# Two transformer layers with top-k attention, memory attention and windowed pooling

A Trainium2 kernel in raw Bass, and a series of changes to it. Each change is traced through the code, then its result is given.

Each layer runs a feed-forward block, a mixer and a second feed-forward block over tokens held in SBUF, with weights streamed through a ring of four slots that the scalar engine rounds into `w_hi` and GpSimd completes into `w_lo`. The mixer's attention is a software pipeline over 48 units (four query tiles of eight heads and four memory heads): the tensor engine forms logits, the vector engine masks them and takes the maximum, the scalar engine exponentiates, and LAG units later the probabilities are transposed, copied out of PSUM and multiplied by the values. The eight PSUM banks are shared: logits rotate over three, transposes use `bank[2]` and `bank[3]`, value products use `bank[5]` and `bank[6]`, and `bank[7]` serves the spread row sums and the pooling matmuls. As banks fall free at the end of the units, `fill` starts the output projection in them. Counting semaphores order the engines, with most targets offset by the layer index.

## The inputs

The reference program's inputs, by name, type and shape:

~~~text
x: float32 [1, 512, 1024]
mem: float32 [1, 256, 1024]
ffn1_norm: float32 [2, 1024]
ffn1_gate: float32 [2, 1024, 2816]
ffn1_up: float32 [2, 1024, 2816]
ffn1_down: float32 [2, 2816, 1024]
mix_norm: float32 [2, 1024]
mem_norm: float32 [2, 1024]
w_in: float32 [2, 1024, 2372]
q_norm: float32 [2, 64]
k_norm: float32 [2, 64]
w_pool: float32 [2, 4, 64, 64]
pool_scale: float32 [2, 256]
w_mem_kv: float32 [2, 1024, 512]
mq_norm: float32 [2, 64]
mk_norm: float32 [2, 64]
w_out: float32 [2, 1024, 1024]
ffn2_norm: float32 [2, 1024]
ffn2_gate: float32 [2, 1024, 2816]
ffn2_up: float32 [2, 1024, 2816]
ffn2_down: float32 [2, 2816, 1024]
~~~

## The kernel

This version passes the check below. Parts that the changes do not touch are left out, as marked.

~~~python
import concourse.bass as bass
from concourse import mybir
P = 128
D = 1024
T = 512
LAYERS = 2
HD = 64
HEADS = 8
IDX_HEADS = 4
MEM_HEADS = 4
MEM = 256
FF = 2816
TOPK = min(256, T // 4)
WINDOWS = (2, 4, 8, 16)
EPS = 1e-6
DC = D // P
TT = T // P
MT = MEM // P
FC = FF // P
SLOT = DC * P
RING = 4
MIX_SLOTS = (("iq", 2), ("ik", 1), ("iw", 1), ("av", 4), ("aq", 4), ("ak", 4), ("mq", 2), ("pu", 2),
             ("mk", 2), ("mv", 2), ("out", 8))
FFN_SLOTS = 2 * FC + FC
MIX_BASE = {}
# ... lines 26 to 29 left out
FFN_BASE = (0, _at)
SLOTS = _at + FFN_SLOTS
assert SLOTS % RING == 0
G_FFN1, G_MIX, G_FFN2, G_MEM = 0, DC, 2 * DC, 3 * DC
G_Q, G_K, G_MQ, G_MK, G_POOL = (4 * DC + i for i in range(5))
PARAMS = 4 * DC + 4 + 2
ZT = HEADS // 2 * 2 + MEM_HEADS // 2
NORMED = ZT + MEM_HEADS // 2
Z_ROWS = 2 * ZT
MK_ROW = 32
MK_ROWS = 2 * (NORMED - ZT)
NROW = MK_ROW + MK_ROWS
C_ID = 0
C_ONES = C_ID + P
C_BLOCK = C_ONES + P
C_CAUSAL = C_BLOCK + P
C_SEL = C_CAUSAL + T
C_SEL_MK = C_SEL + ZT * Z_ROWS
C_INV = C_SEL_MK + (NORMED - ZT) * MK_ROWS
C_INVW = C_INV + 2 * 16
C_EPS = C_INVW + 2
CONSTS = C_EPS + 1
X_PARTS = 4
NEG = -1e30
TAKEN = -3e38
ROUNDS = TOPK // 8
FIRST_ROUNDS = ROUNDS - ZT
UNITS_PER_TILE = HEADS + MEM_HEADS
UNITS = TT * UNITS_PER_TILE
POOL_UNITS = (28, 31)
LAG = 3
OUT_ROUND_UNITS = (9, 11, 21, 23)
OUT_ORDER = [4, 5, 0, 1, 2, 3, 6, 7]
FILL = {UNITS - 1: 0, UNITS: 1, UNITS + 1: 4, UNITS + LAG - 1: 2, UNITS + LAG: 3}
ORDER = [0, 1, 2, 3, 4, 5, 6, 7, 8, 9, "mk"]
NORM_ORDER = [0, 4, 1, 5, 2, 6, 3, 7, 8, 9, 10, 11]
NORM_EARLY = 8
POOL_CHAIN = 14
ROUND_CHAIN = 2 * (TT - 1)
DVE_CHAIN = 104
def build(nc, x_t, mem_t, weights, pool_w, params, consts, spreads, out):
    f32, f32r = mybir.dt.float32, mybir.dt.float32r
    ALU, ACT = mybir.AluOpType, mybir.ActivationFunctionType
    ds = bass.ds
    base = -(-nc.sbuf_base // 64) * 64
    tile_b = T * 4
    def place(name, cols, at, dt=f32, parts=P):
        return nc.alloc_sbuf_tensor_at(name, [parts, cols], dt, offset=at)
    cursor = [base]
    def new(name, cols, dt=f32, parts=P):
        at = cursor[0]
        cursor[0] += -(-cols * 4 // 64) * 64
        return place(name, cols, at, dt, parts)
    x = new("x", DC * T)
    h_at = cursor[0]
    h_hi = new("h_hi", DC * T, f32r)
    h_lo = new("h_lo", DC * T, f32r)
    raw = new("raw", RING * SLOT)
    w_hi = new("w_hi", RING * SLOT, f32r)
    w_lo = new("w_lo", RING * SLOT, f32r)
    a_hi_at = cursor[0]
    a_hi = new("a_hi", FC * T, f32r)
    a_lo_at = cursor[0]
    a_lo = new("a_lo", FC * T, f32r)
# ... lines 94 to 141 left out
    bank = [nc.alloc_psum_tensor(f"bank{i}", [P, 512], f32) for i in range(8)]
    logit_bank = [bank[0], bank[1], bank[4]]
    def chunk(t, j, n=T, size=None):
        return t[:, j * n:j * n + (size or n)]
    def con(at, n=1, parts=P):
        return const[0:parts, at:at + n]
    def sem(name):
        return nc.alloc_semaphore(name)
# ... lines 150 to 224 left out
    ACC = 7
    ACC_BASE = (0, FC * ACC, FC * ACC + 8 * ACC)
    ACC_LAYER = ACC * (2 * FC + 8)
    def unit(n):
        s, h = divmod(n, UNITS_PER_TILE)
        i = TT - 1 - s
        is_mem = h >= HEADS
        return i, (h - HEADS if is_mem else h), is_mem, (MT if is_mem else i + 1)
    def group_end(g):
        s, is_mem = divmod(g, 2)
        return s * UNITS_PER_TILE + (UNITS_PER_TILE if is_mem else HEADS)
    group_after = {group_end(g): g for g in range(2 * TT)}
    def y_bank(g):
        return bank[6 if g % 2 else 5]
    def spread_bank(k):
        return bank[k % 3 if k < NORM_EARLY else (7, 6)[k % 2]]
    def query_tile(g):
        return TT - 1 - g // 2
    passed = sem("passed")
    def wait_apart(eng, s, value):
        eng.wait_ge(s, value)
        eng.sem_inc(passed, 1)
    def on_vector(n):
        return n % 2 == 1
    def group_start(g):
        return group_end(g) - (MEM_HEADS if g % 2 else HEADS)
    def copy_pt(eng, copy, l, n):
        blocks = unit(n)[3]
        eng.wait_ge(ptp_done, l * UNITS + (n + 1))
        if n >= 2:
            eng.wait_ge(pv_done, l * UNITS + (n - 1))
        copy(pt[n % 2][:, 0:blocks * P], bank[2 + n % 2][:, 0:blocks * P])\
            .then_inc(pt_ready[n % 2], 1)
    def head_rms(j):
        return (slice(0, Z_ROWS), T) if j < ZT else (slice(MK_ROW, NROW), MEM)
    with nc.Block() as block:
        @block.sync
        def _(sp):
            def load(n, pos, first=False):
                if not first:
                    sp.wait_ge(w_ready, n + (1 - RING))
                src = weights[ds(n, 1), :, :].rearrange("a p n -> (a p) n")
                sp.dma_start(raw[:, pos * SLOT:(pos + 1) * SLOT], src).then_inc(w_loaded[pos], 16)
# ... lines 268 to 287 left out
        def _(pool):
            G = nc.gpsimd
            steps = [0]
            def rest(l, n):
                pos = n[1] % RING
                s = slice(pos * SLOT, (pos + 1) * SLOT)
                pool.wait_ge(w_hi_done, l * SLOTS + n[0] + (n[1] + 1))
                G.tensor_tensor(out=w_lo[:, s], in0=raw[:, s], in1=w_hi[:, s].bitcast(f32),
                                op=ALU.subtract).then_inc(w_ready, 1)
            def step(l, ins):
                steps[0] += 1
                ins.then_inc(pool_chain, 1)
                pool.wait_ge(pool_chain, l * POOL_CHAIN + steps[0])
# ... lines 301 to 304 left out
                    def shifted_sum(p0, dst, src, by):
                        G.tensor_tensor(out=dst[p0:P, by:T], in0=src[p0:P, by:T],
                                        in1=src[p0:P, 0:T - by], op=ALU.add)
                        step(l, G.tensor_copy(dst[p0:P, 0:by], src[p0:P, 0:by]))
# ... lines 309 to 325 left out
            with pool.Fori(0, LAYERS) as l:
# ... lines 327 to 331 left out
                for k, j in enumerate(NORM_ORDER):
                    t = chunk(z, j) if j < ZT else chunk(mk, j - ZT, MEM)
                    pool.wait_ge(zhi_ready, l * NORMED + (k + 1))
                    G.tensor_tensor(out=zn_lo[j], in0=t, in1=zn_hi[j].bitcast(f32),
                                    op=ALU.subtract).then_inc(zlo_ready, 1)
# ... lines 337 to 345 left out
        def _(pe):
            def mm(out_, lhsT, rhs, start=True, stop=True):
                return nc.tensor.matmul(out_, lhsT, rhs, start=start, stop=stop, skip_group_check=True)
            def passes(out_, w, act, start, stop):
                (whi, wlo), (ahi, alo) = w, act
                mm(out_, whi, ahi, start, False)
                mm(out_, whi, alo, False, False)
                return mm(out_, wlo, ahi, False, stop)
            def weight(pos, at, n=P):
                s = slice(pos * SLOT + at, pos * SLOT + at + n)
                return w_hi[:, s], w_lo[:, s]
            def pair(hi, lo, at, n=T):
                return hi[:, at:at + n], lo[:, at:at + n]
            def project_first(l, ph, n):
                for i in range(2):
                    pe.wait_ge(w_ready, l * SLOTS + (n + i + 1))
                    for part in range(2):
                        for k in range(DC):
                            if i == 0 and part == 0:
                                pe.wait_ge(hi_ready, (l * 3 + ph) * DC + (k + 1))
                            mm(bank[i][:, :], weight((n + i) % RING, k * P)[part], chunk(h_hi, k),
                               part == 0 and k == 0, False)
                for i in range(2):
                    for k in range(DC):
                        if i == 0:
                            pe.wait_ge(lo_ready, (l * 3 + ph) * DC + (k + 1))
                        last = mm(bank[i][:, :], weight((n + i) % RING, k * P)[0], chunk(h_lo, k),
                                  False, k == DC - 1)
                    last.then_inc(slot_done, 1)
            def project(l, n, to, hi, lo, width=T):
                pe.wait_ge(w_ready, l * SLOTS + (n + 1))
                for k in range(DC):
                    last = passes(to, weight(n % RING, k * P), pair(hi, lo, k * width, width),
                                  k == 0, k == DC - 1)
                last.then_inc(slot_done, 1)
            def token_sums(l, ph):
                pe.wait_ge(consts_loaded, 16)
                pe.wait_ge(ssq_ready, l * 3 + (ph + 1))
                mm(bank[4][:, :], con(C_ONES, P), chunk(sq, 0)).then_inc(sum_done, 1)
            def accumulate(pos, hi, lo, start, stop, banks=range(DC), at=0):
                for i, j in enumerate(banks):
# ... lines 387 to 391 left out
            def ffn(l, e):
                ph, ffn_at = 2 * e, FFN_BASE[e]
                def gate_up(f, half):
                    n = ffn_at + 2 * half
                    pe.wait_ge(gu_free, (l * 2 + e) * FC + (f + (half + 1)))
                    at = l * SLOTS + ffn_at + f * 2 + 2 * half
                    for up in range(2):
                        pos = (n + up) % RING
                        pe.wait_ge(w_ready, at + (up + 1))
                        for k in range(DC):
                            last = passes(bank[2 * half + up][:, :], weight(pos, k * P),
                                          pair(h_hi, h_lo, k * T), k == 0, k == DC - 1)
                        last.then_inc(slot_done, 1)
                pe.wait_ge(gu_free, (l * 2 + e) * FC + 1)
                project_first(l, ph, ffn_at)
                token_sums(l, ph)
                gate_up(0, 1)
                with pe.Fori(1, FC // 2) as i:
                    gate_up(i * 2, 0)
                    gate_up(i * 2, 1)
                down_at = ffn_at + 2 * FC
                def down(f, off, start=False, stop=False, **part):
                    at = l * SLOTS + down_at + f + off
                    pe.wait_ge(w_ready, at + 1)
                    pe.wait_ge(a_lo_ready, (l * 2 + e) * FC + (f + (off + 1)))
                    fo = f * T + off * T
                    pos = (down_at + off + (f if isinstance(f, int) else 0)) % RING
                    accumulate(pos, a_hi[:, ds(fo, T)], a_lo[:, ds(fo, T)], start, stop, **part)
                pe.wait_ge(rms_ready, l * 3 + (ph + 1))
                down(0, 0, start=True, banks=range(4, DC))
                pe.wait_ge(gu_free, (l * 2 + e) * FC + (FC + 2))
                down(0, 0, start=True, banks=range(4), at=4)
                down(0, 1)
                with pe.Fori(0, (FC - 2) // RING - 1) as i:
                    for off in range(RING):
                        down(i * RING, 2 + off)
                for off in range(RING):
                    down(FC - RING, off, stop=off == RING - 1)
            def mix(l):
                def at(name, i=0):
                    return MIX_BASE[name] + i
                def heads_sum(j):
                    pe.wait_ge(zsq_ready, l * (ZT + 1) + (j + 1))
                    if ORDER[j] == "mk":
                        for i in range(2):
                            last = mm(bank[6][MK_ROW:NROW, 0:MEM],
                                      con(C_SEL_MK + i * MK_ROWS, MK_ROWS),
                                      t1[:, (j % 2) * T + i * MEM:(j % 2) * T + (i + 1) * MEM],
                                      i == 0, i == 1)
                    else:
                        last = mm(bank[6][0:Z_ROWS, :], con(C_SEL + ORDER[j] * Z_ROWS, Z_ROWS),
                                  chunk(t1, j % 2), j == 0, j == ZT - 1)
                    last.then_inc(zsum_done, 1)
# ... lines 445 to 516 left out
                def spread_rms(k):
                    j = NORM_ORDER[k]
                    if k == 0:
                        pe.wait_ge(spread_ready, l + 1)
                        pe.wait_ge(hr_lo_ready, l * 2 + 1)
                    if k < 3:
                        pe.wait_ge(proj_ready, l * 17 + (13 + k))
                    elif k < NORM_EARLY:
                        pe.wait_ge(zn_ready, l * NORMED + (k - 2))
                    elif k == NORM_EARLY:
                        pe.wait_ge(mcols_ready, l + 1)
                    elif k == NORM_EARLY + 1:
                        pe.wait_ge(hrms_ready, (l + 1) * 2)
                    else:
                        pe.wait_ge(zn_ready, l * NORMED + (k - 1))
                    if j == ZT:
                        pe.wait_ge(hr_lo_ready, l * 2 + 2)
                    rows, n = head_rms(j)
                    to = spread_bank(k)[:, 0:n]
                    mm(to, spread[rows, j * P:(j + 1) * P], hr_hi[rows, 0:n], True, False)
                    mm(to, spread[rows, j * P:(j + 1) * P], hr_lo[rows, 0:n], False, True)\
                        .then_inc(spread_done, 1)
# ... lines 539 to 547 left out
                spread_rms(6)
                pe.wait_ge(w_ready, l * SLOTS + (at("mv") + 2))
                for i in range(MT):
                    for k in range(DC):
                        s, q = divmod(k, 4)
                        last = passes(bank[5][:, i * MEM:(i + 1) * MEM],
                                      pair(m_hi, m_lo, k * MEM + i * P, P),
                                      weight(at("mv", s) % RING, q * MEM, MEM), k == 0, k == DC - 1)
                        if i == MT - 1 and q == 3:
                            last.then_inc(slot_done, 1)
                    if i == 0:
                        spread_rms(7)
                        heads_sum(10)
                pools_after = max(g for n, g in group_after.items() if n + 2 < POOL_UNITS[0])
                def pool_map(i):
                    pe.wait_ge(pool_w_loaded, (l + 1) * 16)
                    pe.wait_ge(pooled_ready, l * 2 + (i + 1))
                    if i == 0:
                        pe.wait_ge(rt_ready, l * 2 * TT + (pools_after + 1))
                    else:
                        pe.wait_ge(ypool_lo, l * 2 + 1)
                    mm(bank[7][:, :], chunk(wpool, i, P),
                       chunk(u, i)).then_inc(pool_done, 1)
                pe.wait_ge(zn_ready, l * NORMED + NORM_EARLY)
                pe.wait_ge(proj_ready, (l + 1) * 17)
                def out_chunk(k, banks=range(DC), done=0):
                    n, c = at("out", k), OUT_ORDER[k]
                    if done < ACC:
                        pe.wait_ge(w_ready, l * SLOTS + (n + 1))
                    accumulate(n % RING, chunk(y_hi, c), chunk(y_lo, c), k == 0, k == DC - 1,
                               banks, done)
                def fill(b):
                    if b == 0:
                        pe.wait_ge(ypool_lo, (l + 1) * 2)
                    if b in (0, 1, 4):
                        pe.wait_ge(lm_ready, l * UNITS + (UNITS - 2 + (0, 1, 4).index(b)))
                    else:
                        pe.wait_ge(pt_ready[b % 2], (l + 1) * (UNITS // 2))
                    at_fill = list(FILL.values()).index(b)
                    out_chunk(0, [b], at_fill)
                    out_chunk(1, [b], at_fill)
                def logits(n):
                    i, h, is_mem, blocks = unit(n)
                    if n >= 3:
                        pe.wait_ge(lm_ready, l * UNITS + (n - 2))
                    p0, j = HD * (h % 2), h // 2
                    qt, kt = (8 + j, 10 + j) if is_mem else (j, 4 + j)
                    if i == TT - 1:
                        pe.wait_ge(zlo_ready, l * NORMED + (NORM_ORDER.index(kt) + 1))
                    q = [t[qt][p0:p0 + HD, i * P:(i + 1) * P] for t in (zn_hi, zn_lo)]
                    k = [t[kt][p0:p0 + HD, 0:blocks * P] for t in (zn_hi, zn_lo)]
                    passes(logit_bank[n % 3][:, 0:blocks * P], q, k, True, True)\
                        .then_inc(logit_done, 1)
                def transpose_p(n):
                    i, h, is_mem, blocks = unit(n)
                    pe.wait_ge(p_ready, l * UNITS + (n + 1))
                    if n >= 2:
                        pe.wait_ge(pt_ready[n % 2], l * (UNITS // 2) + n // 2)
                    for b in range(blocks):
                        last = nc.tensor.transpose(bank[2 + n % 2][:, b * P:(b + 1) * P],
                                                   prob[n % 4][:, b * P:(b + 1) * P], con(C_ID, P))
                    last.then_inc(ptp_done, 1)
                def times_v(n):
                    i, h, is_mem, blocks = unit(n)
                    pe.wait_ge(pt_ready[n % 2], l * (UNITS // 2) + (n // 2 + 1))
                    g = 2 * (TT - 1 - i) + is_mem
                    if h == 0 and g >= 2:
                        pe.wait_ge(y_ready, l * 2 * TT + (g - 1))
                    if n == 0:
                        pe.wait_ge(mv_ready, (l + 1) * MT)
                    if g == 1 and h == 0:
                        pe.wait_ge(zn_ready, (l + 1) * NORMED)
                    p0, j = HD * (h % 2), h // 2
                    for b in range(blocks):
                        val = mv[:, b * MEM + h * HD:b * MEM + (h + 1) * HD] if is_mem else \
                            v[:, b * T + h * HD:b * T + (h + 1) * HD]
                        last = mm(y_bank(g)[p0:p0 + HD, j * P:(j + 1) * P], val,
                                  pt[n % 2][:, b * P:(b + 1) * P], b == 0, b == blocks - 1)
                    last.then_inc(pv_done, 1)
                def spread_sums(g):
                    pe.wait_ge(rinv_ready, l * 2 * TT + (g + 1))
                    if g >= 1:
                        pe.wait_ge(rt_ready, l * 2 * TT + g)
                    if g > pools_after:
                        pe.wait_ge(ypool_lo, (l + 1) * 2)
                    for at_n in range(group_start(g), group_end(g)):
                        j, h = divmod(at_n - group_start(g), 2)
                        last = mm(bank[7][h * HD:(h + 1) * HD, j * P:(j + 1) * P],
                                  rinv[:, at_n:at_n + 1].broadcast_to([P, HD]), con(C_ID, P))
                    last.then_inc(rt_done, 1)
                for n in range(UNITS + LAG + 1):
                    if n in POOL_UNITS:
                        pool_map(POOL_UNITS.index(n))
                    if n < UNITS:
                        logits(n)
                    if NORM_EARLY + n < NORMED:
                        spread_rms(NORM_EARLY + n)
                    if n - 2 in group_after:
                        spread_sums(group_after[n - 2])
                    if 0 <= n - LAG < UNITS:
                        transpose_p(n - LAG)
                    if n in FILL:
                        fill(FILL[n])
                    if 0 <= n - LAG - 1 < UNITS:
                        times_v(n - LAG - 1)
                pe.wait_ge(yt_lo, l * 2 * TT + (2 * TT - 1))
                out_chunk(0, [5], len(FILL))
                out_chunk(1, [5], len(FILL))
                free = list(FILL.values()) + [5]
                out_chunk(2, free)
                pe.wait_ge(yt_lo, (l + 1) * 2 * TT)
                for k in range(3):
                    out_chunk(k, [6, 7], len(free))
                for k in range(3, DC):
                    out_chunk(k)
# ... lines 663 to 666 left out
                ffn(l, 1)
        @block.scalar
        def _(act):
            def prepare(l, ph, gain, last_slot):
                for j in range(DC):
                    act.wait_ge(x_new, (l * 3 + ph) * DC + (j + 1))
                    nc.scalar.activation(chunk(h_hi, j), chunk(x, j), ACT.Copy,
                                         scale=par[:, ds(l * PARAMS + (gain + j), 1)])\
                        .then_inc(hi_ready, 1)
                if ph == 0:
                    for n in range(2 - RING, -1):
                        round_ahead(l, n)
                round_ahead(l, last_slot)
                for half in range(2):
                    s = slice(half * 4 * T, (half + 1) * 4 * T)
                    nc.scalar.activation(sq[:, s], x[:, s], ACT.Square).then_inc(sq_ready, 1)
            def root(l, ph):
                act.wait_ge(consts_loaded, 16)
                act.wait_ge(sum_done, l * 3 + (ph + 1))
                nc.scalar.activation(r[:, :], bank[4][:, :], ACT.Sqrt, bias=con(C_EPS),
                                     scale=1.0 / D).then_inc(rms_ready, 1)
            def round_ahead(l, n, off=0):
                pos = (n + RING) % RING
                s = slice(pos * SLOT, (pos + 1) * SLOT)
                act.wait_ge(slot_done, l * SLOTS + off + (n + RING + 1))
                act.wait_ge(w_loaded[pos], 16 * (SLOTS // RING) * l + off * (16 // RING)
                            + 16 * ((n + RING) // RING + 1))
                nc.scalar.activation(w_hi[:, s], raw[:, s], ACT.Copy).then_inc(w_hi_done, 1)
            def ffn(l, e):
                at = FFN_BASE[e]
                prepare(l, 2 * e, (G_FFN1, G_FFN2)[e], at - 1)
                root(l, 2 * e)
                with act.Fori(0, FC // 2) as i:
                    f = i * 2
                    for half in range(2):
                        done = (l * 2 + e) * FC + f + (half + 1)
                        g = chunk(t1, half)
                        round_ahead(l, at + 2 * half, f * 2)
                        act.wait_ge(gate_ready, done)
                        nc.scalar.activation(g, g, ACT.Silu).then_inc(silu_ready, 1)
                        round_ahead(l, at + 2 * half + 1, f * 2)
                        act.wait_ge(prod_ready, done)
                        nc.scalar.activation(a_hi[:, ds(f * T + half * T, T)], chunk(t2, half),
                                             ACT.Copy).then_inc(a_hi_ready, 1)
                down = at + 2 * FC
                with act.Fori(0, (FC - 1) // RING) as i:
                    for off in range(RING):
                        round_ahead(l, down + off, i * RING)
                if e == 0:
                    for n in range((FC - 1) // RING * RING, FC - 1):
                        round_ahead(l, down + n)
            def mix(l):
                prepare(l, 1, G_MIX, MIX_BASE["iq"] - 1)
                round_ahead(l, MIX_BASE["iq"])
                act.dma_start(mem[:, :], mem_t[:, :]).then_inc(mem_loaded, 16)
                act.dma_start(wpool[:, :], pool_w[ds(l, 1), :, :].rearrange("a p n -> (a p) n"))\
                    .then_inc(pool_w_loaded, 16)
                act.dma_start(spread_in[:, :], spreads[:, :]).then_inc(spread_loaded, 16)
                round_ahead(l, MIX_BASE["iq"] + 1)
                root(l, 1)
# ... lines 727 to 732 left out
                round_ahead(l, MIX_BASE["ik"])
                nc.scalar.activation(sq[:, 0:DC * MEM], mem[:, :], ACT.Square).then_inc(msq_ready, 1)
                for j in range(3):
                    act.wait_ge(proj_ready, l * 17 + (j + 1))
# ... lines 737 to 762 left out
                def squares(j):
                    act.wait_ge(proj_ready, l * 17 + (5 + j if j < ZT else 17))
                    if j >= 2:
                        act.wait_ge(zsum_done, l * (ZT + 1) + (j - 1))
                    src = mk[:, :] if ORDER[j] == "mk" else chunk(z, ORDER[j])
                    nc.scalar.activation(chunk(t1, j % 2), src, ACT.Square).then_inc(zsq_ready, 1)
                def split_hi(k):
                    j = NORM_ORDER[k]
                    act.wait_ge(zn_ready, l * NORMED + (k + 1))
                    t = chunk(z, j) if j < ZT else chunk(mk, j - ZT, MEM)
                    nc.scalar.activation(zn_hi[j], t, ACT.Copy).then_inc(zhi_ready, 1)
                def head_root(stage):
                    rows, n = head_rms(stage * ZT)
                    act.wait_ge(zsum_done, l * (ZT + 1) + (ZT + stage))
                    nc.scalar.activation(hrms[rows, 0:n], bank[6][rows, 0:n], ACT.Sqrt,
                                         bias=const[rows, C_EPS:C_EPS + 1],
                                         scale=1.0 / HD).then_inc(hrms_ready, 1)
                def head_hi(stage):
                    rows, n = head_rms(stage * ZT)
                    act.wait_ge(hinv_ready, l * 2 + (stage + 1))
                    nc.scalar.activation(hr_hi[rows, 0:n], hrms[rows, 0:n], ACT.Copy)\
                        .then_inc(hr_hi_ready, 1)
# ... lines 785 to 796 left out
                head_root(1)
                act.wait_ge(slot_done, l * SLOTS + (RING + MIX_BASE["mv"] + 2))
                act.wait_ge(mcols_ready, l + 1)
                for i in range(MT):
                    nc.scalar.activation(chunk(mv, i, MEM), chunk(bank[5], i, MEM), ACT.Copy,
                                         scale=rmem_col[:, i:i + 1]).then_inc(mv_ready, 1)
                head_hi(1)
                def pool_hi(i):
                    act.wait_ge(pool_done, l * 2 + (i + 1))
                    nc.scalar.activation(chunk(y_hi, 4 + i), bank[7][:, :], ACT.Copy,
                                         scale=par[:, ds(l * PARAMS + (G_POOL + i), 1)])\
                        .then_inc(ypool_hi, 1)
                def act_copy(to, src):
                    return nc.scalar.activation(to, src, ACT.Copy)
                def exps(n):
                    i, h, is_mem, blocks = unit(n)
                    act.wait_ge(lm_ready, l * UNITS + (n + 1))
                    if n >= 4:
                        act.wait_ge(ptp_done, l * UNITS + (n - 3))
                    nc.scalar.activation(prob[n % 4][:, 0:blocks * P], chunk(t2, n % 2, T, blocks * P),
                                         ACT.Exp, bias=negmax[:, n:n + 1], scale=-1.0,
                                         accum_out=rowsum[:, n:n + 1]).then_inc(p_ready, 1)
                def copy_rt(g):
                    act.wait_ge(rt_done, l * 2 * TT + (g + 1))
                    if g >= 1:
                        act.wait_ge(y_ready, l * 2 * TT + g)
                    c = (group_end(g) - group_start(g)) // 2 * P
                    nc.scalar.activation(rt[:, 0:c], bank[7][:, 0:c], ACT.Copy).then_inc(rt_ready, 1)
                def split_y(g):
                    i, is_mem = query_tile(g), g % 2
                    n = 2 if is_mem else 4
                    y = y_hi[:, (6 if is_mem else 0) * T:(8 if is_mem else 4) * T]
                    act.wait_ge(y_ready, l * 2 * TT + (g + 1))
                    nc.scalar.activation(y.rearrange("p (c t) -> p c t", t=T)[:, :, i * P:(i + 1) * P],
                                         yt[:, 0:n * P].rearrange("p (c t) -> p c t", t=P),
                                         ACT.Copy).then_inc(yt_hi, 1)
                for n in range(UNITS + LAG + 2):
                    if 0 <= n - LAG < UNITS and not on_vector(n - LAG):
                        copy_pt(act, act_copy, l, n - LAG)
                    if n < UNITS:
                        exps(n)
                    if NORM_EARLY + n < NORMED:
                        split_hi(NORM_EARLY + n)
                    if n in OUT_ROUND_UNITS:
                        round_ahead(l, MIX_BASE["out"] - RING + OUT_ROUND_UNITS.index(n))
                    if n - 1 in POOL_UNITS:
                        pool_hi(POOL_UNITS.index(n - 1))
                    if n - 2 in group_after:
                        copy_rt(group_after[n - 2])
                    if n - LAG - 1 in group_after:
                        split_y(group_after[n - LAG - 1])
                for k in range(DC - 1):
                    round_ahead(l, MIX_BASE["out"] + k)
            act.wait_ge(params_loaded, 16)
            round_ahead(0, -RING)
            round_ahead(0, 1 - RING)
            with act.Fori(0, LAYERS) as l:
                ffn(l, 0)
                mix(l)
                ffn(l, 1)
        @block.vector
        def _(dve):
            V = nc.vector
            links = [0]
            def link(l, ins):
                links[0] += 1
                ins.then_inc(dve_chain, 1)
                dve.wait_ge(dve_chain, l * DVE_CHAIN + links[0])
            def prepare(l, ph, gain):
                for j in range(DC):
                    dve.wait_ge(hi_ready, (l * 3 + ph) * DC + (j + 1))
                    V.scalar_tensor_tensor(out=chunk(h_lo, j), in0=chunk(x, j),
                                           scalar=par[:, ds(l * PARAMS + (gain + j), 1)],
                                           in1=chunk(h_hi, j).bitcast(f32), op0=ALU.mult,
                                           op1=ALU.subtract).then_inc(lo_ready, 1)
                dve.wait_ge(sq_ready, (l * 3 + ph) * 2 + 2)
                for half in (4 * T, 2 * T):
                    link(l, V.tensor_tensor(out=sq[:, 0:half], in0=sq[:, 0:half],
                                            in1=sq[:, half:2 * half], op=ALU.add))
                V.tensor_tensor(out=sq[:, 0:T], in0=sq[:, 0:T], in1=sq[:, T:2 * T],
                                op=ALU.add).then_inc(ssq_ready, 1)
            def invert(l, ph):
                dve.wait_ge(rms_ready, l * 3 + (ph + 1))
                V.reciprocal(r[:, :], r[:, :]).then_inc(r_ready, 1)
                wait_apart(dve, r_ready, l * 3 + (ph + 1))
            def update(l, ph, acc_at, slot_at, scale):
                for j in range(DC):
                    if j < ACC:
# ... lines 885 to 890 left out
            def ffn(l, e):
                ph = 2 * e
                prepare(l, ph, (G_FFN1, G_FFN2)[e])
                invert(l, ph)
                with dve.Fori(0, FC // 2) as i:
                    f = i * 2
                    for half in range(2):
                        done = (l * 2 + e) * FC + f + (half + 1)
                        slot = l * SLOTS + f * 2 + (RING + FFN_BASE[e] + 2 * half)
                        g, h = chunk(t1, half), chunk(t2, half)
                        dve.wait_ge(slot_done, slot + 1)
                        V.tensor_tensor(out=g, in0=bank[2 * half][:, :], in1=r[:, :],
                                        op=ALU.mult).then_inc(gate_ready, 1)
                        dve.wait_ge(slot_done, slot + 2)
                        V.tensor_tensor(out=h, in0=bank[2 * half + 1][:, :], in1=r[:, :],
                                        op=ALU.mult).then_inc(gu_free, 1)
                        dve.wait_ge(gu_free, done + 2)
                        dve.wait_ge(silu_ready, done)
                        V.tensor_tensor(out=h, in0=g, in1=h, op=ALU.mult).then_inc(prod_ready, 1)
                        dve.wait_ge(a_hi_ready, done)
                        V.tensor_tensor(out=a_lo[:, ds(f * T + half * T, T)], in0=h,
                                        in1=a_hi[:, ds(f * T + half * T, T)].bitcast(f32),
                                        op=ALU.subtract).then_inc(a_lo_ready, 1)
                update(l, ph, ACC_BASE[2 * e] + ACC * (FC - 1), FFN_BASE[e] + FFN_SLOTS, 0.5)
            def mix(l):
                prepare(l, 1, G_MIX)
                invert(l, 1)
                def evacuate(j, slot, out_, in_, rr):
                    dve.wait_ge(slot_done, l * SLOTS + (RING + slot + 1))
                    V.tensor_tensor(out=out_, in0=in_, in1=rr, op=ALU.mult).then_inc(proj_ready, 1)
# ... lines 921 to 981 left out
                def head_inverse(stage):
                    rows, n = head_rms(stage * ZT)
                    dve.wait_ge(hrms_ready, l * 2 + (stage + 1))
                    V.reciprocal(hrms[rows, 0:n], hrms[rows, 0:n]).then_inc(hinv_ready, 1)
# ... lines 986 to 991 left out
                def normalise(k):
                    j = NORM_ORDER[k]
                    gain = ([G_Q] * 4 + [G_K] * 4 + [G_MQ] * 2 + [G_MK] * 2)[j]
                    dve.wait_ge(spread_done, l * NORMED + (k + 1))
                    t = chunk(z, j) if j < ZT else chunk(mk, j - ZT, MEM)
                    V.scalar_tensor_tensor(out=t, in0=t, scalar=par[:, ds(l * PARAMS + gain, 1)],
# ... lines 998 to 1005 left out
                for k in range(5):
                    normalise(k)
                dve.wait_ge(slot_done, l * SLOTS + (RING + MIX_BASE["mk"] + 2))
                dve.wait_ge(rmem_ready, l + 1)
                for i in range(2):
                    last = V.tensor_tensor(out=chunk(mk, i, MEM), in0=chunk(bank[4], i, MEM),
                                           in1=rmem[:, :], op=ALU.mult)
                last.then_inc(proj_ready, 1)
                for k in range(5, NORM_EARLY):
                    normalise(k)
                head_inverse(1)
                head_lo(1)
                dve.wait_ge(bias_ready, l + 1)
                def pool_lo(i):
                    dve.wait_ge(ypool_hi, l * 2 + (i + 1))
                    V.scalar_tensor_tensor(out=chunk(y_lo, 4 + i), in0=bank[7][:, :],
                                           scalar=par[:, ds(l * PARAMS + (G_POOL + i), 1)],
                                           in1=chunk(y_hi, 4 + i).bitcast(f32), op0=ALU.mult,
                                           op1=ALU.subtract).then_inc(ypool_lo, 1)
                def mask_and_max(n):
                    i, h, is_mem, blocks = unit(n)
                    if is_mem:
                        bias = con(C_CAUSAL, MEM)
                    elif i == 0:
                        bias = con(C_CAUSAL + T - P, P)
                    else:
                        bias = score[:, score_at[i]:score_at[i] + blocks * P]
                    if n >= 2:
                        dve.wait_ge(p_ready, l * UNITS + (n - 1))
                    wait_apart(dve, logit_done, l * UNITS + (n + 1))
                    V.tensor_tensor_reduce(out=chunk(t2, n % 2, T, blocks * P),
                                           in0=logit_bank[n % 3][:, 0:blocks * P], in1=bias,
                                           scale=-HD ** -0.5, scalar=-TAKEN, op0=ALU.add, op1=ALU.min,
                                           accum_out=negmax[:, n:n + 1]).then_inc(lm_ready, 1)
                def invert_sums(g):
                    units = slice(group_start(g), group_end(g))
                    dve.wait_ge(p_ready, l * UNITS + group_end(g))
                    V.reciprocal(rinv[:, units], rowsum[:, units]).then_inc(rinv_ready, 1)
                def over_sums(g):
                    dve.wait_ge(pv_done, l * UNITS + group_end(g))
                    dve.wait_ge(rt_ready, l * 2 * TT + (g + 1))
                    if g >= 1:
                        dve.wait_ge(yt_lo, l * 2 * TT + g)
                    c = (group_end(g) - group_start(g)) // 2 * P
                    V.tensor_tensor(out=yt[:, 0:c], in0=y_bank(g)[:, 0:c], in1=rt[:, 0:c],
                                    op=ALU.mult).then_inc(y_ready, 1)
                def split_y(g):
                    i, is_mem = query_tile(g), g % 2
                    n = 2 if is_mem else 4
                    lo, hi = (t[:, (6 if is_mem else 0) * T:(8 if is_mem else 4) * T]
                              .rearrange("p (c t) -> p c t", t=T)[:, :, i * P:(i + 1) * P]
                              for t in (y_lo, y_hi))
                    dve.wait_ge(yt_hi, l * 2 * TT + (g + 1))
                    V.tensor_tensor(out=lo, in0=yt[:, 0:n * P].rearrange("p (c t) -> p c t", t=P),
                                    in1=hi.bitcast(f32), op=ALU.subtract).then_inc(yt_lo, 1)
                for n in range(UNITS + LAG + 3):
                    if n < UNITS:
                        mask_and_max(n)
                    if 0 <= n - LAG < UNITS and on_vector(n - LAG):
                        copy_pt(dve, V.tensor_copy, l, n - LAG)
                    if n in group_after:
                        invert_sums(group_after[n])
                    if n - LAG - 1 in group_after:
                        over_sums(group_after[n - LAG - 1])
                    if NORM_EARLY + n < NORMED:
                        normalise(NORM_EARLY + n)
                    if n - 1 in POOL_UNITS:
                        pool_lo(POOL_UNITS.index(n - 1))
                    if n - LAG - 2 in group_after:
# ... lines 1075 to 1083 left out
                mix(l)
                ffn(l, 1)
            assert links[0] == DVE_CHAIN, links[0]
def _constants():
    import numpy as np
    c = np.zeros((P, CONSTS), np.float32)
    p = np.arange(P)
    c[:, C_ID:C_ID + P] = np.eye(P)
    c[:, C_ONES:C_ONES + P] = 1
    c[:, C_BLOCK:C_BLOCK + P] = p[:, None] // HD == p[None, :] // HD
    c[:, C_CAUSAL + T - P:C_CAUSAL + T] = np.where(p[None, :] <= p[:, None], 0, NEG)
    for half in range(2):
        for j in range(ZT):
            c[half * HD:(half + 1) * HD, C_SEL + j * Z_ROWS + 2 * j + half] = 1
        for i in range(NORMED - ZT):
            c[half * HD:(half + 1) * HD, C_SEL_MK + i * MK_ROWS + 2 * i + half] = 1
    for i in range(2):
        for half in range(2):
            w = WINDOWS[2 * i + half]
# ... lines 1103 to 1114 left out
def _by_output(w, n):
    return w.reshape(DC, P, n, P).transpose(2, 1, 0, 3).reshape(n, P, SLOT)
def _weight_stream(a, l):
    import numpy as np
    def ffn(gate, up, down):
        gu = np.stack([_by_output(gate, FC), _by_output(up, FC)], 1).reshape(2 * FC, P, SLOT)
        return [gu, down.reshape(FC, P, SLOT)]
    def by_tokens(w, chunks):
        return w.reshape(DC // chunks, chunks, P, -1).transpose(0, 2, 1, 3).reshape(-1, P, SLOT)
# ... lines 1124 to 1135 left out
def kernel(**inputs):
# ... lines 1137 to 1140 left out
    def transposed(m):
        return m.reshape(-1, DC, P).transpose(2, 1, 0).reshape(P, -1)
# ... lines 1143 to 1165 left out
    for name, v in data.items():
        arrays[name] = np.ascontiguousarray(v)
        args.append(nc.dram_tensor(name, arrays[name].shape, mybir.dt.from_np(arrays[name].dtype),
                                   kind="ExternalInput").ap())
    out = nc.dram_tensor("out_t", (P, DC * T), mybir.dt.float32, kind="ExternalOutput").ap()
# ... lines 1171 to 1175 left out
~~~

## The check

Each version is built for the chip and then run in the instruction-level simulator with its race detector on. The run must end, and the outputs must be finite and agree with the reference within bounds. A version can fail by a data race (a PSUM bank conflict among them), a semaphore race, a deadlock, NaN or inf, wrong values, a read of memory that it has not written, or a refusal by the build. The simulator fills memory that was never written with NaN and refuses most reads of bytes that still belong to an earlier tile.

## Change 1, to the kernel above

~~~diff
--- before.py
+++ after.py
@@ -56,7 +56,7 @@
 FIRST_ROUNDS = ROUNDS - ZT
 UNITS_PER_TILE = HEADS + MEM_HEADS
 UNITS = TT * UNITS_PER_TILE
-POOL_UNITS = (28, 31)
+POOL_UNITS = (28, 30)
 LAG = 3
 OUT_ROUND_UNITS = (9, 11, 21, 23)
 OUT_ORDER = [4, 5, 0, 1, 2, 3, 6, 7]
@@ -565,8 +565,8 @@
                     if i == 0:
                         pe.wait_ge(rt_ready, l * 2 * TT + (pools_after + 1))
                     else:
-                        pe.wait_ge(ypool_lo, l * 2 + 1)
-                    mm(bank[7][:, :], chunk(wpool, i, P),
+                        pe.wait_ge(y_ready, l * 2 * TT + (pools_after + 1))
+                    mm(bank[7 - i][:, :], chunk(wpool, i, P),
                        chunk(u, i)).then_inc(pool_done, 1)
                 pe.wait_ge(zn_ready, l * NORMED + NORM_EARLY)
                 pe.wait_ge(proj_ready, (l + 1) * 17)
@@ -629,7 +629,7 @@
                     if g >= 1:
                         pe.wait_ge(rt_ready, l * 2 * TT + g)
                     if g > pools_after:
-                        pe.wait_ge(ypool_lo, (l + 1) * 2)
+                        pe.wait_ge(ypool_lo, l * 2 + 1)
                     for at_n in range(group_start(g), group_end(g)):
                         j, h = divmod(at_n - group_start(g), 2)
                         last = mm(bank[7][h * HD:(h + 1) * HD, j * P:(j + 1) * P],
@@ -803,7 +803,7 @@
                 head_hi(1)
                 def pool_hi(i):
                     act.wait_ge(pool_done, l * 2 + (i + 1))
-                    nc.scalar.activation(chunk(y_hi, 4 + i), bank[7][:, :], ACT.Copy,
+                    nc.scalar.activation(chunk(y_hi, 4 + i), bank[7 - i][:, :], ACT.Copy,
                                          scale=par[:, ds(l * PARAMS + (G_POOL + i), 1)])\
                         .then_inc(ypool_hi, 1)
                 def act_copy(to, src):
@@ -1018,7 +1018,7 @@
                 dve.wait_ge(bias_ready, l + 1)
                 def pool_lo(i):
                     dve.wait_ge(ypool_hi, l * 2 + (i + 1))
-                    V.scalar_tensor_tensor(out=chunk(y_lo, 4 + i), in0=bank[7][:, :],
+                    V.scalar_tensor_tensor(out=chunk(y_lo, 4 + i), in0=bank[7 - i][:, :],
                                            scalar=par[:, ds(l * PARAMS + (G_POOL + i), 1)],
                                            in1=chunk(y_hi, 4 + i).bitcast(f32), op0=ALU.mult,
                                            op1=ALU.subtract).then_inc(ypool_lo, 1)
~~~

The change moves the second pooling matmul to unit 30 and into bank[6], read there by pool_hi and pool_lo, and lets spread_sums wait for the first ypool_lo only. Two things are to be checked: whether times_v writes bank[6] again only after pool_lo(1) has read it, and whether y_ready at pools_after + 1 means that over_sums has finished with bank[6] before pool_map(1) writes it.

Groups end at units 8, 12, 20, 24, 32, 36, 44 and 48, so `pools_after` is 3. `y_bank` gives `bank[6]` to odd groups: group 3 is units 20 to 23 and group 5 is units 32 to 35. times_v(32) runs in turn 36, behind times_v(31), which waits for the layer's sixteenth count of `pt_ready[1]`. That count is copy_pt(31), issued by the vector engine in turn 34, while pool_lo(1) stands in its turn 31. The Trainium skill (PSUM — Partial Sum Buffer) gives VectorE's queue as strict FIFO, so pool_lo(1) has read first, and it waits for pool_hi(1) through `ypool_hi`.

Each over_sums raises `y_ready` once, eight a layer, and the fourth is over_sums(3), the last reader of group 3's `bank[6]`. pool_map(1), in turn 30, waits for that count. over_sums(3) is in vector turn 28 and needs only tensor work up to turn 28, so the wait is met.

`bank[7]` now holds the first pooling product alone, so one `ypool_lo` suffices for spread_sums(4).

Verdict: it passes the check.

Result: the version passed the check.

## Change 2, on top of change 1

~~~diff
--- before.py
+++ after.py
@@ -613,6 +613,8 @@
                     g = 2 * (TT - 1 - i) + is_mem
                     if h == 0 and g >= 2:
                         pe.wait_ge(y_ready, l * 2 * TT + (g - 1))
+                    if h == 0 and g > pools_after and is_mem:
+                        pe.wait_ge(ypool_lo, (l + 1) * 2)
                     if n == 0:
                         pe.wait_ge(mv_ready, (l + 1) * MT)
                     if g == 1 and h == 0:
@@ -629,7 +631,7 @@
                     if g >= 1:
                         pe.wait_ge(rt_ready, l * 2 * TT + g)
                     if g > pools_after:
-                        pe.wait_ge(ypool_lo, l * 2 + 1)
+                        pe.wait_ge(ypool_lo, (l + 1) * 2)
                     for at_n in range(group_start(g), group_end(g)):
                         j, h = divmod(at_n - group_start(g), 2)
                         last = mm(bank[7][h * HD:(h + 1) * HD, j * P:(j + 1) * P],
~~~

The change adds a wait for both ypool_lo increments before times_v starts a later memory group, and makes spread_sums wait for both as well. Two things are to be checked: whether the new condition in times_v covers the first write to bank[6] after pool_map(1), and whether pool_hi(1) and pool_lo(1) can always finish without anything the tensor engine issues behind these waits.

In times_v, `y_bank(g)` is `bank[6]` for odd g. Group 3 ends at unit 24, before pool_map(1) in turn 30; group 4 writes `bank[5]`; group 5 opens at unit 32, in turn 36. There h is 0, g is 5, above `pools_after` = 3, and is_mem is true, so the added wait stands in front of the first rewrite of `bank[6]`. Its target `(l + 1) * 2` is both pool_lo counts of the layer, and pool_lo(1) itself waits for `ypool_hi` at l * 2 + 2. Both readers are therefore finished.

The earlier of the two waits is spread_sums(4), in tensor turn 34. pool_hi(1) is in scalar turn 31, behind copy_pt(28) and exps(31); these need transpose_p(28) of tensor turn 31, times_v(26) of turn 30, and logits(31) through mask_and_max(31). pool_lo(1) is in vector turn 31, behind mask_and_max(31). pool_map(1) was issued in turn 30. Everything needed comes from tensor turns up to 31, so neither wait can hold back its own source.

Verdict: it passes the check.

Result: the version passed the check.

## Change 3, to the kernel above

~~~diff
--- before.py
+++ after.py
@@ -57,10 +57,10 @@
 UNITS_PER_TILE = HEADS + MEM_HEADS
 UNITS = TT * UNITS_PER_TILE
 POOL_UNITS = (28, 31)
-LAG = 3
+LAG = 2
 OUT_ROUND_UNITS = (9, 11, 21, 23)
 OUT_ORDER = [4, 5, 0, 1, 2, 3, 6, 7]
-FILL = {UNITS - 1: 0, UNITS: 1, UNITS + 1: 4, UNITS + LAG - 1: 2, UNITS + LAG: 3}
+FILL = {UNITS - 1: 0, UNITS: 1, UNITS + 1: 4, UNITS + 2: 2, UNITS + 3: 3}
 ORDER = [0, 1, 2, 3, 4, 5, 6, 7, 8, 9, "mk"]
 NORM_ORDER = [0, 4, 1, 5, 2, 6, 3, 7, 8, 9, 10, 11]
 NORM_EARLY = 8
~~~

The change lowers LAG to 2, so transposes, copies and times_v follow logits one unit sooner, and writes the last two FILL keys as UNITS + 2 and UNITS + 3. Two things are to be checked: whether the waits still order every reuse of pt, prob, bank[2] and bank[3], and whether every key of FILL is reached by the tensor engine's loop over range(UNITS + LAG + 1).

The reuse waits count units. copy_pt(n) waits for `pv_done` at n - 1, so times_v(n - 2) has left `pt[n % 2]`; transpose_p(n) waits in `pt_ready` for copy_pt(n - 2) before rewriting `bank[2 + n % 2]`; exps(n) waits for transpose_p(n - 4) before rewriting `prob[n % 4]`. LAG appears in none of them, and they hold.

With UNITS 48 and LAG 2 the tensor loop covers n = 0 to 50. FILL has keys 47 to 51, so key 51, `bank[3]`, is never met. Chunks 0 and 1 miss that bank, two accumulations at position 4, below ACC = 7. `ACC_BASE` allots the mixer 8 * 7 = 56 counts after 154; layer 0 reaches 154 + 54 = 208. `bank[3]` would also hold a wrong sum, but no output gets that far.

On the pattern of the feed-forward block's update call, the mixer's update takes column j at 154 + 49 + j + 1: column 5 needs 209. So `x_new` stays at 16 + 5 = 21, and the scalar engine's prepare waits for 22. `hi_ready` stays at 21, and project_first in ffn(l, 1) waits for 22. Further accumulations are its `down` calls, behind that wait: the circle is closed.

Verdict: it deadlocks.

Result: the version deadlocked.

~~~text
DeadlockException: Deadlock detected!
simulate(): machine quiescent with 9 timeline(s) still parked — deadlock:
  Core 0: ACT waits for DVE, DVE waits for PE, PE waits for ACT.
  The program has branches, so an instruction said to be still to come may never run.
  Core 0: ACT is stuck at I-6795 (FusedRegOps, just before kernel.py:673): x_new (Sem117) is 21 and must be >= 22. DVE I-5220 (TensorScalarPtr, kernel.py:888) adds 1 on each pass of its loop, and DVE is stuck in that loop at I-6470; 23 more instructions would add to it.
  Core 0: DVE is stuck at I-6470 (TensorScalarPtr, kernel.py:888): acc_done (Sem107) is 208 and must be >= 209. PE I-704 (Matmult, kernel.py:348) adds 1 on each pass of its loop, and PE is stuck in that loop at I-3053; 193 more instructions would add to it.
[cut]
~~~

## Change 4, on top of change 2

~~~diff
--- before.py
+++ after.py
@@ -245,7 +245,7 @@
         eng.wait_ge(s, value)
         eng.sem_inc(passed, 1)
     def on_vector(n):
-        return n % 2 == 1
+        return False
     def group_start(g):
         return group_end(g) - (MEM_HEADS if g % 2 else HEADS)
     def copy_pt(eng, copy, l, n):
@@ -558,7 +558,7 @@
                     if i == 0:
                         spread_rms(7)
                         heads_sum(10)
-                pools_after = max(g for n, g in group_after.items() if n + 2 < POOL_UNITS[0])
+                pools_after = max(g for n, g in group_after.items() if n + LAG < POOL_UNITS[0])
                 def pool_map(i):
                     pe.wait_ge(pool_w_loaded, (l + 1) * 16)
                     pe.wait_ge(pooled_ready, l * 2 + (i + 1))
@@ -631,7 +631,7 @@
                     if g >= 1:
                         pe.wait_ge(rt_ready, l * 2 * TT + g)
                     if g > pools_after:
-                        pe.wait_ge(ypool_lo, (l + 1) * 2)
+                        pe.wait_ge(ypool_lo, l * 2 + 1)
                     for at_n in range(group_start(g), group_end(g)):
                         j, h = divmod(at_n - group_start(g), 2)
                         last = mm(bank[7][h * HD:(h + 1) * HD, j * P:(j + 1) * P],
@@ -644,14 +644,14 @@
                         logits(n)
                     if NORM_EARLY + n < NORMED:
                         spread_rms(NORM_EARLY + n)
-                    if n - 2 in group_after:
-                        spread_sums(group_after[n - 2])
                     if 0 <= n - LAG < UNITS:
                         transpose_p(n - LAG)
                     if n in FILL:
                         fill(FILL[n])
                     if 0 <= n - LAG - 1 < UNITS:
                         times_v(n - LAG - 1)
+                    if n - LAG in group_after:
+                        spread_sums(group_after[n - LAG])
                 pe.wait_ge(yt_lo, l * 2 * TT + (2 * TT - 1))
                 out_chunk(0, [5], len(FILL))
                 out_chunk(1, [5], len(FILL))
@@ -843,8 +843,8 @@
                         round_ahead(l, MIX_BASE["out"] - RING + OUT_ROUND_UNITS.index(n))
                     if n - 1 in POOL_UNITS:
                         pool_hi(POOL_UNITS.index(n - 1))
-                    if n - 2 in group_after:
-                        copy_rt(group_after[n - 2])
+                    if n - LAG in group_after:
+                        copy_rt(group_after[n - LAG])
                     if n - LAG - 1 in group_after:
                         split_y(group_after[n - LAG - 1])
                 for k in range(DC - 1):
~~~

The change gives every copy_pt to the scalar engine, moves spread_sums behind times_v and it and copy_rt to LAG units after a group, and relaxes the spread_sums wait to one ypool_lo. Two things are to be checked: whether spread_sums writes bank[7] only after all pooling reads of it, and whether the waits among copy_pt, copy_rt, spread_sums and pool_map form no cycle.

The pooling products lie apart: pool_map(0) writes `bank[7]` in turn 28 and pool_map(1) writes `bank[6]` in turn 30, and pool_hi and pool_lo read `bank[7 - i]`. The first `ypool_lo` is pool_lo(0), which waited for pool_hi(0). `pools_after` is still 3, since 24 + 3 < 28, so spread_sums(4), now in turn 35, is the next writer of `bank[7]` and waits for that count. `bank[6]` keeps the wait for both counts in times_v(32).

In scalar turn n, copy_pt(n - 3) needs transpose_p(n - 3) of tensor turn n and times_v(n - 5) of turn n - 1. That transpose needs exps(n - 3) and copy_pt(n - 5), both from earlier scalar turns. For a group ending at unit E, spread_sums and copy_rt are in turn E + 3; copy_rt also needs the previous group's over_sums, which is in vector turn E or earlier. pool_map(0), in turn 28, needs copy_rt(3) of scalar turn 27, and pool_map(1) needs over_sums(3) of vector turn 28. Each of these waits points to an earlier turn or an earlier step of the same turn, so no circle forms.

Verdict: it passes the check.

Result: the version passed the check.

## Change 5, on top of change 2

~~~diff
--- before.py
+++ after.py
@@ -558,7 +558,7 @@
                     if i == 0:
                         spread_rms(7)
                         heads_sum(10)
-                pools_after = max(g for n, g in group_after.items() if n + 2 < POOL_UNITS[0])
+                pools_after = max(g for n, g in group_after.items() if n + LAG < POOL_UNITS[0])
                 def pool_map(i):
                     pe.wait_ge(pool_w_loaded, (l + 1) * 16)
                     pe.wait_ge(pooled_ready, l * 2 + (i + 1))
@@ -631,7 +631,7 @@
                     if g >= 1:
                         pe.wait_ge(rt_ready, l * 2 * TT + g)
                     if g > pools_after:
-                        pe.wait_ge(ypool_lo, (l + 1) * 2)
+                        pe.wait_ge(ypool_lo, l * 2 + 1)
                     for at_n in range(group_start(g), group_end(g)):
                         j, h = divmod(at_n - group_start(g), 2)
                         last = mm(bank[7][h * HD:(h + 1) * HD, j * P:(j + 1) * P],
@@ -644,14 +644,14 @@
                         logits(n)
                     if NORM_EARLY + n < NORMED:
                         spread_rms(NORM_EARLY + n)
-                    if n - 2 in group_after:
-                        spread_sums(group_after[n - 2])
                     if 0 <= n - LAG < UNITS:
                         transpose_p(n - LAG)
                     if n in FILL:
                         fill(FILL[n])
                     if 0 <= n - LAG - 1 < UNITS:
                         times_v(n - LAG - 1)
+                    if n - LAG in group_after:
+                        spread_sums(group_after[n - LAG])
                 pe.wait_ge(yt_lo, l * 2 * TT + (2 * TT - 1))
                 out_chunk(0, [5], len(FILL))
                 out_chunk(1, [5], len(FILL))
@@ -843,8 +843,8 @@
                         round_ahead(l, MIX_BASE["out"] - RING + OUT_ROUND_UNITS.index(n))
                     if n - 1 in POOL_UNITS:
                         pool_hi(POOL_UNITS.index(n - 1))
-                    if n - 2 in group_after:
-                        copy_rt(group_after[n - 2])
+                    if n - LAG in group_after:
+                        copy_rt(group_after[n - LAG])
                     if n - LAG - 1 in group_after:
                         split_y(group_after[n - LAG - 1])
                 for k in range(DC - 1):
@@ -1061,10 +1061,10 @@
                     V.tensor_tensor(out=lo, in0=yt[:, 0:n * P].rearrange("p (c t) -> p c t", t=P),
                                     in1=hi.bitcast(f32), op=ALU.subtract).then_inc(yt_lo, 1)
                 for n in range(UNITS + LAG + 3):
+                    if 0 <= n - LAG < UNITS and on_vector(n - LAG):
+                        copy_pt(dve, V.tensor_copy, l, n - LAG)
                     if n < UNITS:
                         mask_and_max(n)
-                    if 0 <= n - LAG < UNITS and on_vector(n - LAG):
-                        copy_pt(dve, V.tensor_copy, l, n - LAG)
                     if n in group_after:
                         invert_sums(group_after[n])
                     if n - LAG - 1 in group_after:
~~~

The change runs spread_sums after times_v and it and copy_rt LAG units after a group, relaxes the ypool_lo wait, and puts the vector engine's copy_pt before mask_and_max. Two things are to be checked: whether ptp_done for that copy_pt can be reached without the lm_ready of the mask_and_max behind it, and whether one ypool_lo covers every pooling read of bank[7] before spread_sums writes it.

In vector turn n, copy_pt(n - 3) needs `ptp_done` from transpose_p(n - 3), in tensor turn n. Ahead of it there stands logits(n), which waits for `lm_ready` at n - 2, raised by mask_and_max(n - 3). The transpose itself needs exps(n - 3), fed by the same mask_and_max, and copy_pt(n - 5). The `pv_done` wait asks for times_v(n - 5), of tensor turn n - 1. pool_map(0), in turn 28, needs copy_rt(3) of scalar turn 27, which sits behind exps(27) and so needs mask_and_max(27); pool_map(1), in turn 30, needs over_sums(3) of vector turn 28. None of these asks for mask_and_max(n).

Only pool_map(0) puts a pooling product in `bank[7]`; the second goes to `bank[7 - 1]`. Its readers are pool_hi(0) and, after `ypool_hi`, pool_lo(0), which raises the first `ypool_lo`. spread_sums(3) is in turn 27, before pool_map(0), and its copy_rt is awaited through `rt_ready` at 4. spread_sums(4) is in turn 35 and waits for that first count, so every pooling read of `bank[7]` precedes it.

Verdict: it passes the check.

Result: the version passed the check.

## Change 6, on top of change 1

~~~diff
--- before.py
+++ after.py
@@ -245,7 +245,7 @@
         eng.wait_ge(s, value)
         eng.sem_inc(passed, 1)
     def on_vector(n):
-        return n % 2 == 1
+        return False
     def group_start(g):
         return group_end(g) - (MEM_HEADS if g % 2 else HEADS)
     def copy_pt(eng, copy, l, n):
@@ -613,6 +613,8 @@
                     g = 2 * (TT - 1 - i) + is_mem
                     if h == 0 and g >= 2:
                         pe.wait_ge(y_ready, l * 2 * TT + (g - 1))
+                    if h == 0 and g > pools_after and is_mem:
+                        pe.wait_ge(ypool_lo, (l + 1) * 2)
                     if n == 0:
                         pe.wait_ge(mv_ready, (l + 1) * MT)
                     if g == 1 and h == 0:
~~~

The change gives every copy_pt to the scalar engine and makes times_v wait for both ypool_lo increments before a later memory group. Two things are to be checked: whether the scalar engine, now serving both pt buffers in order with exps and copy_rt, can always meet the pt_ready waits, and whether the ypool_lo waits in times_v and spread_sums protect bank[6] and bank[7] until pool_lo has read them.

times_v(n - 4), in tensor turn n, needs copy_pt(n - 4) of scalar turn n - 1, and transpose_p(n - 3) needs copy_pt(n - 5) of scalar turn n - 2. In scalar turn n, copy_pt(n - 3) comes first and asks for transpose_p(n - 3) and times_v(n - 5), from tensor turns n and n - 1; exps(n) then needs mask_and_max(n), fed by logits(n), which precede that transpose. For a group ending at unit E, copy_rt in turn E + 2 needs spread_sums of tensor turn E + 2 and the previous group's over_sums, in vector turn E or earlier. Each `pt_ready` still gets 24 counts a layer, so every target is met.

pool_map(1) writes `bank[6]` in turn 30. Its next writer is times_v(32) in turn 36, with g = 5, is_mem true and h = 0, and the added wait asks for both pool_lo counts. pool_map(0) alone writes a pooling product to `bank[7]`; spread_sums(4), in turn 34, waits for the first `ypool_lo`, raised by pool_lo(0) after pool_hi(0). Both banks are read before they are rewritten.

Verdict: it passes the check.

Result: the version passed the check.

## Change 7, on top of change 1

~~~diff
--- before.py
+++ after.py
@@ -613,6 +613,8 @@
                     g = 2 * (TT - 1 - i) + is_mem
                     if h == 0 and g >= 2:
                         pe.wait_ge(y_ready, l * 2 * TT + (g - 1))
+                    if h == 0 and g > pools_after and is_mem:
+                        pe.wait_ge(ypool_lo, (l + 1) * 2)
                     if n == 0:
                         pe.wait_ge(mv_ready, (l + 1) * MT)
                     if g == 1 and h == 0:
@@ -1059,10 +1061,10 @@
                     V.tensor_tensor(out=lo, in0=yt[:, 0:n * P].rearrange("p (c t) -> p c t", t=P),
                                     in1=hi.bitcast(f32), op=ALU.subtract).then_inc(yt_lo, 1)
                 for n in range(UNITS + LAG + 3):
+                    if 0 <= n - LAG < UNITS and on_vector(n - LAG):
+                        copy_pt(dve, V.tensor_copy, l, n - LAG)
                     if n < UNITS:
                         mask_and_max(n)
-                    if 0 <= n - LAG < UNITS and on_vector(n - LAG):
-                        copy_pt(dve, V.tensor_copy, l, n - LAG)
                     if n in group_after:
                         invert_sums(group_after[n])
                     if n - LAG - 1 in group_after:
~~~

The change adds a wait in times_v for both ypool_lo increments before a later memory group, and issues the vector engine's copy_pt ahead of mask_and_max. Two things are to be checked: whether transpose_p can raise the ptp_done that copy_pt awaits without the mask_and_max now behind it, and whether bank[6] and bank[7] are rewritten only after pool_lo(1) and pool_lo(0) respectively have read them.

copy_pt(m) stands in vector turn m + 3 and waits for transpose_p(m), in tensor turn m + 3. Ahead of that transpose is logits(m + 3), whose `lm_ready` target m + 1 is mask_and_max(m), three vector turns back; the transpose's own `p_ready` comes from exps(m), fed by the same instruction. A spread_sums in the same tensor turn needs invert_sums of vector turn m + 1, because it runs two units after its group; pool_map(1), in turn 30, needs over_sums(3) of vector turn 28. The `pv_done` wait needs times_v(m - 2), of tensor turn m + 2. None needs mask_and_max(m + 3), so the new order cannot stall.

`bank[6]` receives pool_map(1) in turn 30, and the next writer is times_v(32) in turn 36. There h is 0, g is 5 and is_mem is true, so it waits for `ypool_lo` at (l + 1) * 2, which includes pool_lo(1). `bank[7]` receives pool_map(0) in turn 28, and spread_sums(4), in turn 34, waits for the count at l * 2 + 1, which pool_lo(0) raises. Each pool_lo follows its pool_hi through `ypool_hi`.

Verdict: it passes the check.

Result: the version passed the check.
